# A change to a kernel

A Trainium2 kernel in Tile. Each change is traced through the code before it is run; then its result is given, and at the end why.

## The inputs

From the reference program:

~~~python
D_MODEL = 1024
BATCH = 1
SEQ = 256
DEPTH = 1
SB_HEADS = 8
SB_HEAD_DIM = 64
SB_WIDTH = SB_HEADS * SB_HEAD_DIM
SB_BLOCK = 128
GLA_HEADS = 4
GLA_DK = 64
GLA_DV = 128
GLA_KW = GLA_HEADS * GLA_DK
GLA_VW = GLA_HEADS * GLA_DV
GLA_RANK = 16
GLA_TAU = 16.0
GLA_CHUNK = 64
D_FF = 2816
CONV_WIDTH = 3
EPS = 1e-6
IN_SIZES = (SB_WIDTH, SB_WIDTH, SB_WIDTH,
            GLA_KW, GLA_KW, GLA_VW, GLA_VW,
            GLA_RANK,
            D_MODEL, D_MODEL)
IN_TOTAL = sum(IN_SIZES)
D_POOL = D_MODEL // 2
POOL_WINDOWS = (2, 4, 8, 16)
N_POOL_GROUPS = len(POOL_WINDOWS)
POOL_GROUP_DIM = D_POOL // N_POOL_GROUPS
V_HEAD_DIM = 64
N_HEADS = (D_MODEL // 2) // V_HEAD_DIM
D_ATTN = N_HEADS * V_HEAD_DIM
D_MIX = D_POOL + D_ATTN
QK_NOPE_DIM = 64
QK_ROPE_DIM = 32
QK_DIM = QK_NOPE_DIM + QK_ROPE_DIM
Q_LORA_RANK = D_MODEL // 4
KV_LORA_RANK = D_MODEL // 8
ROPE_THETA = 10000.0
Q_BLOCK = 128
D_IN_PROJ = D_POOL + Q_LORA_RANK + KV_LORA_RANK + QK_ROPE_DIM
N_EXPERTS = 32
def setup_inputs(seed=0):
    out = dict(first_inputs(seed))
    for name, value in second_inputs(seed + 1).items():
        if name != "x":
            out[name + "_2"] = value
    return out
def setup_inputs(seed=0):
    import zlib
    import numpy as np
    out = dict(_drawn_inputs(seed))
    spreads = {}
    factors = {'b_gate': 2.955, 'conv_b': 3.005, 'b_gate_up_2': 8.0, 'b_down_2': 8.0, 'b_router_2': 3.091}
    for name, (base, spread) in spreads.items():
        noise = np.random.default_rng([zlib.crc32(name.encode()), seed]).standard_normal(out[name].shape)
        drawn = base * np.exp(spread * noise) if base else spread * noise
        out[name] = __import__('jax').numpy.asarray(drawn.astype(out[name].dtype))
    for name, factor in factors.items():
        out[name] = (out[name] * factor).astype(out[name].dtype)
    return out
~~~

## The kernel

This version passes the check below. Parts that the changes do not touch are left out, as marked.

~~~python
from contextlib import ExitStack
import numpy as np
import concourse.bass as bass
import concourse.tile as tile
from concourse import mybir
F32 = mybir.dt.float32
F32R = mybir.dt.float32r
BF16 = mybir.dt.bfloat16
I32 = mybir.dt.int32
U32 = mybir.dt.uint32
AF = mybir.ActivationFunctionType
OP = mybir.AluOpType
AX = mybir.AxisListType
PSUM = bass.MemoryType.PSUM
PE = mybir.EngineType.PE
P = 128
T = 256
D = 1024
DC = 8
NF = 22
NE = 32
CAP = 64
EPS = 1e-6
NEG = -1.0e30
RING_A = 3
RING_B = 2
RING_C = 5
RING = RING_A + RING_B + RING_C
QSCALE = 96.0 ** -0.5
ALPHA = 1.702
LIMIT = 7.0
VEC = {}
_n = 0
for _name, _w in (("norm_mix", 8), ("b_gate", 16), ("gla_norm", 4), ("norm_ffn", 8), ("conv_w", 66),
                  ("conv_b", 22), ("norm_final", 8), ("attn_norm", 8), ("b_pool", 4), ("pool_scale", 4),
                  ("q_a", 2), ("kv_a", 1), ("out_pool", 4), ("out_attn", 4)):
    VEC[_name] = (_n, _n + _w)
    _n += _w
NVEC = _n
CST = {}
_n = 0
for _name, _w in (("suf", 128), ("ugla", 128), ("sbmask", 128), ("mlamask", 128), ("glamask", 128),
                  ("invcnt", 64), ("rope", 8), ("ksel", 64)):
    CST[_name] = (_n, _n + _w)
    _n += _w
# ... lines 46 to 52 stand in the diff
TWO_PI = 6.283185307179586
MAGIC = 12582912.0
PI_LO = 3.1415925
TWO_PI_PARTS = (6.28125, 0.0019350051879882812, 3.0199159795074593e-07)
W_IN_ORDER = (("gqk", 1536), ("gv", 2048), ("sbq", 0), ("sbk", 512), ("sbv", 1024), ("gr", 2560),
              ("gs0", 3088), ("gs1", 3600), ("gg0", 4112), ("gg1", 4624))
def constants():
    i = np.arange(P)
    c = np.zeros((P, NCST), np.float32)
# ... lines 62 to 64 left out
    put("suf", np.where(i[:, None] >= i[None, :], -1.0, 0.0))
    same = (i[:, None] // 64) == (i[None, :] // 64)
    put("ugla", np.where(same & (i[:, None] <= i[None, :]), 1.0 / 16.0, 0.0))
    put("sbmask", np.where(i[:, None] < i[None, :], 0.0, NEG))
    put("mlamask", np.where(i[None, :] <= i[:, None], 0.0, NEG))
    put("glamask", np.where(same & (i[:, None] <= i[None, :]), 1.0, 0.0))
    t = np.arange(16)
    put("invcnt", np.concatenate([1.0 / np.minimum(t + 1, w) for w in (2, 4, 8, 16)])[None, :])
    r = np.zeros((P, 8), np.float32)
    half = 16
    inv = (np.float32(10000.0) ** (-np.arange(half, dtype=np.float32) / np.float32(half))).astype(np.float32)
    for p in range(P):
        j = p % 32
        r[p, 0] = inv[j % 16]
        cos = (p // 32) % 2 == 0
        r[p, 1] = -1.0 if cos else 0.0
        r[p, 2] = np.float32(np.pi / 2) if cos else 0.0
        r[p, 3] = 0.0 if cos else (-1.0 if j < 16 else 1.0)
    put("rope", r)
# ... lines 84 to 90 stand in the diff
    return c, d
def layout(inp):
    a = {k: np.asarray(v) for k, v in inp.items()}
    o = {}
    o["xT"] = a["x"][0].T.reshape(DC, P, T).transpose(1, 0, 2)
    col = lambda v: np.asarray(v).reshape(-1, P).T
    vec = np.zeros((P, NVEC), np.float32)
    for name, v in (("norm_mix", a["norm_mix_g"]), ("b_gate", a["b_gate"]), ("gla_norm", a["gla_norm_g"]),
# ... lines 99 to 107 left out
    kp = lambda m: m.reshape(-1, P, m.shape[-1]).transpose(1, 0, 2)
    o["wga"] = kp(w[:, 3072:3088])
    o["win"] = np.stack([kp(w[:, s:s + 512]) for _, s in W_IN_ORDER])
    o["wau"] = a["w_alpha_up"][0]
    o["bal"] = a["b_alpha"]
    o["wbr"] = np.stack([kp(a["w_branch_sb"][0]), kp(a["w_branch_gla"][0])])
    o["wout"] = np.stack([kp(a["w_out"][0][:, s:s + 512]) for s in (0, 512)])
    wf = a["w_ffn_in"][0]
    o["wfi"] = np.stack([kp(np.concatenate([wf[:, b:b + 128] for b in
# ... lines 117 to 121 left out
    o["win2"] = np.stack([kp(np.concatenate([w2[:, 512:896]] + [kr, kr[:, 16:], kr[:, :16]] * 2, 1)), kp(w2[:, :512])])
    wq = a["w_q_b_2"][0].reshape(256, 8, 96)
    o["wq"] = kp(np.concatenate([wq, wq[:, :, 80:96], wq[:, :, 64:80]], 2).reshape(256, 1024))
    wkv = a["w_kv_b_2"][0].reshape(128, 8, 128)
    o["wkv"] = np.concatenate([wkv[:, :, :64].reshape(128, 512), wkv[:, :, 64:].reshape(128, 512)], 1)
    o["wpool"] = a["w_pool_2"][0].transpose(1, 0, 2)
    o["pos"] = a["positions_2"]
    o["wo2"] = kp(a["w_out_2"][0])
    o["gffn"] = col(a["g_ffn_norm_2"])
    o["gfin"] = a["g_final_2"].reshape(1, D)
    o["wr"] = kp(a["w_router_2"][0])
    o["br"] = a["b_router_2"]
    wgu = a["w_gate_up_2"][0].reshape(NE, 2, 4, P, 2, D)
# ... lines 135 to 140 stand in the diff
def build(nc, tc, a, out, dump=lambda name, ap: None, upto=99):
    ctx = ExitStack()
    mm = nc.tensor.matmul
    act = nc.scalar.activation
    vtt = nc.vector.tensor_tensor
    vts = nc.vector.tensor_scalar
    stt = nc.vector.scalar_tensor_tensor
    with ctx:
# ... lines 149 to 156 stand in the diff
        mmp = fenter(tc.tile_pool(name="mm", bufs=4, space=PSUM))
        hl = fenter(tc.tile_pool(name="hl", side="right", bufs=3))
        fc = fenter(tc.tile_pool(name="fc", side="right", bufs=1))
# ... lines 160 to 168 stand in the diff
        def load(pool, name, shape, ap, dt=F32, eng=None):
            t = pool.tile(shape, dt, name=name)
# ... lines 171 to 187 stand in the diff
        xs = ExitStack()
        xp = xs.enter_context(tc.tile_pool(name="xp", side="right", bufs=1))
        xT = xp.tile([P, DC, T], F32, name="xT")
        for c in range(2):
            nc.sync.dma_start(out=xT[:, 4 * c:4 * c + 4, :], in_=a["xT"][:, 4 * c:4 * c + 4, :])
        vecs = load(fc, "vecs", [P, NVEC], a["vecs"])
        cst2 = load(cp, "cst2", [P, NCS2], a["cst2"])
        gf2 = load(cp, "gf2", [P, DC], a["gffn"])
        cst = load(fc, "cst", [P, NCST], a["cst"])
# ... lines 197 to 202 left out
        def const2(name):
            s, e = CS2[name]
            return cst2[:, s:e]
        ident = const2("ident")
        ones = cp.tile([P, P], F32, name="ones")
        nc.vector.memset(ones, 1.0)
        nones = fc.tile([P, P], F32, name="nones")
        nc.vector.memset(nones, -1.0)
        def rstd(ps, n, name):
# ... lines 212 to 214 left out
            vts(u, ps, 1.0 / n, EPS, op0=OP.mult, op1=OP.add)
            act(l, u, AF.Ln)
            act(y, l, AF.Exp, scale=-0.5)
            vtt(l, y, y, op=OP.mult)
            vtt(l, l, u, op=OP.mult)
            vts(l, l, -0.5, 1.5, op0=OP.mult, op1=OP.add)
            vtt(y, y, l, op=OP.mult)
            return y
        def split(src, n, name="", pool=None):
# ... lines 224 to 226 left out
            act(hi, src, AF.Copy)
            vtt(lo, src, hi[:].bitcast(F32), op=OP.subtract)
            return hi, lo
        def split3(src, k, n):
# ... lines 231 to 234 left out
            act(hv, src, AF.Copy)
            vtt(lv, src, hv.bitcast(F32), op=OP.subtract)
            return hv, lv
        def unit_b(ps, hv, lv, xh, xl, nk, start=True, stop=True):
            for k in range(nk):
                mm(ps, hv[:, k, :], xh[:, k, :], start=start and k == 0, stop=False, skip_group_check=True)
                mm(ps, hv[:, k, :], xl[:, k, :], start=False, stop=False, skip_group_check=True)
            for k in range(nk):
                mm(ps, lv[:, k, :], xh[:, k, :], start=False, stop=stop and k == nk - 1, skip_group_check=True)
        def tile_b(w, nk, xh, xl, evac, units=4):
            wv = w[:, :nk * units * 128].rearrange("p (k n) -> p k n", k=nk)
            per = 1024 // (nk * 128)
            ps = None
            hv = lv = None
            for u in range(units):
                if u % per == 0:
                    hv, lv = split3(wv[:, :, u * 128:(u + per) * 128], nk, per * 128)
                if u % 2 == 0:
                    ps = bank(mmp, "mm")
                o = (u % per) * 128
# ... lines 255 to 259 left out
        def tile_a(w, xh, xl, evac):
            wv = w[:].rearrange("p (k n) -> p k n", k=DC)
            ps = [bank(mmp, "mm") for _ in range(2)]
            for u in range(4):
                hv, lv = split3(wv[:, 2 * u:2 * u + 2, :], 2, 512)
                for part in range(3):
                    for kk in range(2):
                        k = 2 * u + kk
                        for tt in range(2):
                            lhs = (xh, xl, xh)[part][:, k, tt * 128:(tt + 1) * 128]
                            mm(ps[tt], lhs, (hv, hv, lv)[part][:, kk, :], start=u == 0 and part == 0 and kk == 0,
                               stop=u == 3 and part == 2 and kk == 1)
# ... lines 272 to 285 left out
        def colsum(sq, nk, ps, start=True, stop=True):
# ... lines 287 to 305 left out
        ap1 = ats.enter_context(tc.tile_pool(name="ap1", side="right", bufs=1))
# ... lines 307 to 313 left out
        for j, (name, _) in enumerate(W_IN_ORDER):
# ... lines 315 to 337 left out
        def ev_cols(dst, j0, scale=None):
# ... lines 339 to 362 left out
        for tt in range(2):
# ... lines 364 to 369 left out
        act(t1, t1, AF.Exp, scale=-1.0)
        act(t1, t1, AF.Ln, bias=1.0)
# ... lines 372 to 389 left out
        vtt(fl(qd), fl(gq), e1, op=OP.mult)
        e2 = s2()
        act(e2, cumf, AF.Exp, scale=-1.0)
        vtt(fl(ki), fl(gk), e2, op=OP.mult)
# ... lines 394 to 398 left out
        vtt(fl(ke), fl(gk), e3, op=OP.mult)
        fill(fillers, 2)
        gm = ap1.tile([P, 1, 128], I32, name="gm")
# ... lines 402 to 405 left out
        for tt in range(2):
# ... lines 407 to 410 left out
        for par in range(2):
            for hh in range(2):
                for tt in range(2):
                    rows = slice(par * 64, par * 64 + 64)
# ... lines 415 to 441 left out
        og = [bank(aux, "aux") for _ in range(2)]
        for par in range(2):
            rows = slice(par * 64, par * 64 + 64)
# ... lines 445 to 468 left out
        act(gl, gl, AF.Exp, scale=-0.5)
# ... lines 470 to 478 left out
        def sb_z(h):
            rows = slice((h % 2) * 64, (h % 2) * 64 + 64)
            z = bank(aux, "aux")
            mm(z[:, 0:256], sbk[rows, h // 2, 0:128], sbq[rows, h // 2, :], start=True, stop=False,
               skip_group_check=True)
            mm(z[:, 256:384], sbk[rows, h // 2, 128:256], sbq[rows, h // 2, 128:256], start=False, stop=False,
               skip_group_check=True)
# ... lines 486 to 502 left out
        def sb_o(h, w, ops):
            o = ops[(h % 2) * 64:(h % 2) * 64 + 64, 0:256]
            mm(o, sbv[:, 0, h * 64:(h + 1) * 64], w[:, 0:256], start=True, stop=False, skip_group_check=True)
            mm(o[:, 128:256], sbv[:, 1, h * 64:(h + 1) * 64], w[:, 256:384], start=False, stop=True,
               skip_group_check=True)
# ... lines 508 to 524 left out
        for i, _ in enumerate(sb()):
            fill(fillers, 2 if i % 3 else 1)
        while fillers:
            fill(fillers, 1)
        dump("osb", sh[:].bitcast(F32))
        table("silu_and_others")
        posi = ap1.tile([P, T], I32, name="posi")
        nc.gpsimd.dma_start(out=posi, in_=a["pos"].to_broadcast([P, T]))
# ... lines 533 to 540 left out
        gts(kk, kk, MAGIC, None, op0=OP.subtract)
        for cpi in TWO_PI_PARTS:
            stt(ang, kk, -cpi, ang, op0=OP.mult, op1=OP.add)
        vts(ang, ang, PI_LO, -PI_LO, op0=OP.min, op1=OP.max)
        act(kk, ang, AF.Abs)
        vts(kk, kk, rope[:, 1:2], rope[:, 2:3], op0=OP.mult, op1=OP.add)
        stt(ang, ang, rope[:, 3:4], kk, op0=OP.mult, op1=OP.add)
        vts(ang, ang, PI_LO, -PI_LO, op0=OP.min, op1=OP.max)
        act(cs, ang, AF.Sin)
        bg2 = fc.tile([P, 16], F32, name="bg2")
        vts(bg2, vec("b_gate", 0, 16), 0.5, None, op0=OP.mult)
# ... lines 552 to 556 left out
        for h in range(4):
            o = gl[:, h % 2, (h // 2) * 256:(h // 2 + 1) * 256]
            stt(o, o, vec("gla_norm", h), gr[:, h, :], op0=OP.mult, op1=OP.mult)
        gow = gl[:].rearrange("p a (b t) -> p b a t", b=2)
        for b in range(2):
            act(gh[:, 2 * b:2 * b + 2, :], gow[:, b, :, :], AF.Copy)
            vtt(glo[:, 2 * b:2 * b + 2, :], gow[:, b, :, :], gh[:, 2 * b:2 * b + 2, :].bitcast(F32), op=OP.subtract)
        dump("ogla", gh.bitcast(F32))
        for g in range(8):
            for q in (g, g + 8):
                act(gates[:, q, :], gates[:, q, :], AF.Tanh, scale=0.5, bias=bg2[:, q:q + 1])
# ... lines 568 to 571 left out
        for c2 in range(4):
            hs = [split3(v[:, :, c2 * 256:(c2 + 1) * 256], 4, 256) for v in wv]
            pb = [bank(mmp, "mm") for _ in range(2)]
            for b, (xa, xb) in enumerate(((sh, sl), (gh, glo))):
# ... lines 576 to 581 left out
            stt(ya, gates[:, c:c + 2, :].rearrange("p k t -> p (k t)"), 1.0, pb[0], op0=OP.add, op1=OP.mult)
            stt(yb, gates[:, 8 + c:10 + c, :].rearrange("p k t -> p (k t)"), 1.0, pb[1], op0=OP.add, op1=OP.mult)
            nc.gpsimd.tensor_tensor(ya, ya, yb, op=OP.add)
            act(yh[:, c:c + 2, :].rearrange("p k t -> p (k t)"), ya, AF.Copy)
            vtt(yl[:, c:c + 2, :].rearrange("p k t -> p (k t)"), ya,
                yh[:, c:c + 2, :].rearrange("p k t -> p (k t)").bitcast(F32), op=OP.subtract)
# ... lines 588 to 592 left out
        def ev_out(t0):
            def f(j, ps):
                c = 4 * t0 + 2 * j
                stt(x1[:, c:c + 2, :].rearrange("p k t -> p (k t)"), ps, 0.5,
                    xT[:, c:c + 2, :].rearrange("p k t -> p (k t)"), op0=OP.mult, op1=OP.add)
                q = tp.tile([P, 2, T], F32, name="t3")
                act(q, x1[:, c:c + 2, :], AF.Square)
                for i in range(2):
                    vts(fg[:, c + i, :], x1[:, c + i, :], vec("norm_ffn", c + i), None, op0=OP.mult)
                act(fh[:, c:c + 2, :], fg[:, c:c + 2, :], AF.Copy)
                vtt(flo[:, c:c + 2, :], fg[:, c:c + 2, :], fh[:, c:c + 2, :].bitcast(F32), op=OP.subtract)
                colsum(q, 2, st[:, :T], start=c == 0, stop=c == 6)
            return f
        for j in range(2):
            run(tile_b(wload(a["wout"][j].rearrange("p k n -> p (k n)")), DC, yh, yl, ev_out(j)))
        dump("x1", x1)
# ... lines 609 to 616 stand in the diff
        apad = [tp.tile([P, T + 2], F32, name="apad%d" % i, bufs=1) for i in range(2)]
        for t in apad:
            nc.vector.memset(t[:, 0:2], 0.0)
        actq = {}
        def ffn_pair(j, hv, lv):
            ps = bank(mmp, "mm")
            unit_b(ps[:, 0:T], hv[0], lv[0], fh, flo, DC)
            unit_b(ps[:, T:2 * T], hv[1], lv[1], fh, flo, DC)
            ap = apad[j % 2]
            vtt(ap[:, 2:T + 2], ps[:, 0:T], rf, op=OP.mult)
            g = tp.tile([P, T], F32, name="ffg")
            vtt(g, ps[:, T:2 * T], rf, op=OP.mult)
            b = tp.tile([P, T], F32, name="ffb")
            nc.gpsimd.tensor_scalar(b, ap[:, 0:T], vec("conv_w", j), vec("conv_b", j), op0=OP.mult, op1=OP.add)
            stt(b, ap[:, 1:T + 1], vec("conv_w", 22 + j), b, op0=OP.mult, op1=OP.add)
            stt(b, ap[:, 2:T + 2], vec("conv_w", 44 + j), b, op0=OP.mult, op1=OP.add)
# ... lines 633 to 636 left out
            act(hi, g, AF.Copy)
            vtt(lo, g, hi[:].bitcast(F32), op=OP.subtract)
            actq[j] = (hi, lo)
        def ffn_out(k, hv, lv, cs=range(8), first=False, last=False):
            hi, lo = actq[k]
            for c in cs:
# ... lines 643 to 645 left out
                mm(o, w1, hi, start=first and c % 2 == 0, stop=False, skip_group_check=True)
                mm(o, w1, lo, start=False, stop=False, skip_group_check=True)
                mm(o, w2, hi, start=False, stop=last, skip_group_check=True)
        wo = {}
        done = 0
        for j in range(11):
# ... lines 652 to 659 left out
            for i in range(2):
                hv, lv = zip(*[split3(wv[:, :, (2 * i + s) * 128:(2 * i + s + 1) * 128], DC, 128) for s in range(2)])
# ... lines 662 to 666 left out
        while done < NF - 2:
# ... lines 668 to 679 left out
        bX = enter(tc.tile_pool(name="bX", side="left", bufs=1))
        bx = ExitStack()
        b2x = bx.enter_context(tc.tile_pool(name="b2x", side="left", bufs=1))
        X = bX.tile([P, DC, T], F32, name="X")
# ... lines 684 to 688 left out
        for c in range(DC):
            hc = h2[:, c, :]
            act(vh[:, c, :], hc, AF.Copy, scale=gfa[:, c:c + 1])
            stt(vl[:, c, :], hc, gfa[:, c:c + 1], vh[:, c, :].bitcast(F32), op0=OP.mult, op1=OP.subtract)
# ... lines 693 to 695 left out
            act(q[:, 1, c % 2, :], hc, AF.Square, scale=vec("norm_final", c))
            if c % 2 == 1:
                q_ = tp.tile([P, 2, T], F32, name="nsa", bufs=2)
                vtt(q_, q[:, :, 0, :], q[:, :, 1, :], op=OP.add)
                mm(st, ones, q_[:].rearrange("p a t -> p (a t)"), start=c == 1, stop=c == DC - 1)
# ... lines 701 to 709 left out
        act(f12(y12), f12(y12), AF.Exp, scale=-0.5)
# ... lines 711 to 720 left out
        b2 = front.enter_context(tc.tile_pool(name="b2", side="right", bufs=1))
# ... lines 722 to 729 left out
        wexp = [eload(i) for i in range(RING_A + RING_B)]
# ... lines 731 to 751 left out
        ra = b2.tile([P, 2, T], F32, name="pt", bufs=2)
        rb = b2.tile([P, 2, T], F32, name="pt", bufs=2)
# ... lines 754 to 756 left out
        act(rb, rb, AF.Exp, scale=-0.5)
# ... lines 758 to 776 left out
        ps = bank(mmp, "mm")
# ... lines 778 to 791 left out
        for tt in range(2):
# ... lines 793 to 854 left out
        def mla_t(pr):
            ps = bank(mmp, "mm")
            for i in range(3):
                nc.tensor.transpose(ps[:, i * 128:(i + 1) * 128], pr[:, i * 128:(i + 1) * 128], ident)
            pt = b2.tile([P, 384], F32, name="pt", bufs=2)
            nc.scalar.copy(pt, ps[:, 0:384])
            return pt
        def mla_o(p, pts):
            ops = bank(mmp, "mm")
            for st_ in range(2):
                for i in range(2):
                    h = 2 * p + i
                    o = ops[i * 64:i * 64 + 64, 128 * st_:256]
                    mm(o, V[:, st_, h * 64:(h + 1) * 64], pts[i][:, 256 * st_:256 + 128 * st_], start=st_ == 0,
                       stop=st_ == 1, skip_group_check=True)
            act(q3[:, p, :], ops[:, 0:T], AF.Square)
            act(mh[:, 4 + p, :], ops[:, 0:T], AF.Copy, scale=vec("out_attn", p))
            stt(ml[:, 4 + p, :], ops[:, 0:T], vec("out_attn", p), mh[:, 4 + p, :].bitcast(F32),
                op0=OP.mult, op1=OP.subtract)
        def heads():
            prs, pts = {}, {}
            for i in range(8 + 4):
# ... lines 877 to 879 left out
                if 0 <= i - 2 < 8:
                    pts[i - 2] = mla_t(prs.pop(i - 2))
                    yield
                if i >= 4 and i % 2 == 0:
                    mla_o((i - 4) // 2, [pts.pop(i - 4), pts.pop(i - 3)])
                    yield
        yb = [[bank(aux, "aux") for _ in range(2)] for _ in range(2)]
        def out_part(half, ys, first):
            for k in range(4):
                kc = 4 * half + k
                hi, lo = split(wo2[half][:, k * 1024:(k + 1) * 1024], 1024)
                for tt in range(2):
                    s_ = slice(tt * 128, (tt + 1) * 128)
                    for nh in range(2):
                        n_ = slice(nh * 512, (nh + 1) * 512)
                        for part in range(3):
                            mm(ys[tt][nh], (mh, ml, mh)[part][:, kc, s_], (hi, hi, lo)[part][:, n_],
                               start=first and k == 0 and part == 0, stop=k == 3 and part == 2, skip_group_check=True)
                    yield
        def residual():
            for tt in range(2):
                for c in range(DC):
                    mm(yb[tt][c // 4][:, (c % 4) * 128:(c % 4 + 1) * 128], X[:, c, tt * 128:(tt + 1) * 128], ident,
                       start=c % 4 == 0, stop=False, skip_group_check=True)
# ... lines 904 to 908 left out
        for _ in hd:
# ... lines 910 to 917 left out
        x2m = bX.tile([P, 2, D], F32, name="X")
        x2 = x2m
        for tt in range(2):
            for nh in range(2):
                nc.scalar.copy(x2[:, tt, nh * 512:(nh + 1) * 512], yb[tt][nh])
        ya = [[bank(aux, "aux") for _ in range(2)] for _ in range(2)]
        op1 = out_part(1, ya, True)
        for _ in range(3):
            next(op1)
        sta = bank(mmp, "mm")
        for tt in range(2):
            for c in range(4):
                mm(sta[:, tt:tt + 1], q3[:, c, tt * 128:(tt + 1) * 128], ones[:, 0:1], start=c == 0, stop=c == 3)
        run(op1)
        rt_ = b2.tile([P, 2], F32, name="rt_")
        vts(rt_, sta[:, 0:2], 1.0 / 512, EPS, op0=OP.mult, op1=OP.add)
        act(rt_, rt_, AF.Ln)
        act(rt_, rt_, AF.Exp, scale=-0.5)
        for tt in range(2):
            for nh in range(2):
                n_ = slice(nh * 512, (nh + 1) * 512)
                stt(x2m[:, tt, n_], ya[tt][nh], rt_[:, tt:tt + 1], x2[:, tt, n_], op0=OP.mult, op1=OP.add)
# ... lines 940 to 947 stand in the diff
        pm = rt.enter_context(tc.tile_pool(name="pm", bufs=4, space=PSUM))
        bgu = load(mo, "bgu", [P, 512], a["bgu"])
        bdn = load(mo, "bdn", [NE, D], a["bdn"])
        wexp += [eload(i) for i in range(RING_A + RING_B, RING)]
        def token_rstd(name, src, junk):
            ss = mo.tile([P, 2, 2], F32, name="ss")
            for tt in range(2):
                for nh in range(2):
                    act(junk, src(tt, nh), AF.Square, accum_out=ss[:, tt, nh:nh + 1])
            u = mo.tile([P, 2], F32, name="tr_u")
            l = mo.tile([P, 2], F32, name="tr_l")
            r = mo.tile([P, 2], F32, name=name)
            vtt(u, ss[:, :, 0], ss[:, :, 1], op=OP.add)
            vts(u, u, 1.0 / D, EPS, op0=OP.mult, op1=OP.add)
            act(l, u, AF.Ln)
            act(r, l, AF.Exp, scale=-0.5)
            vtt(l, r, r, op=OP.mult)
            vtt(l, l, u, op=OP.mult)
            vts(l, l, -0.5, 1.5, op0=OP.mult, op1=OP.add)
            vtt(r, r, l, op=OP.mult)
            return r
        hT = rp.tile([P, 2, DC, 128], F32, name="hT")
        lps = bank(pm, "pm")
        for tt in range(2):
            for nh in range(2):
                ps = bank(pm, "pm")
                for j in range(4):
                    nc.tensor.transpose(ps[:, j * 128:(j + 1) * 128],
                                        x2m[:, tt, nh * 512 + j * 128:nh * 512 + (j + 1) * 128], ident)
                o = hT[:, tt, 4 * nh:4 * nh + 4, :].rearrange("p a b -> p (a b)")
                (nc.scalar.copy if nh == 0 else nc.vector.tensor_copy)(o, ps)
        for tt in range(2):
            for c in range(DC):
                mm(lps[:, tt * NE:(tt + 1) * NE], hT[:, tt, c, :], wr[:, c, :], start=c == 0, stop=c == DC - 1)
        y = [[bank(aux, "aux") for _ in range(2)] for _ in range(2)]
        for tt in range(2):
            for nh in range(2):
                mm(y[tt][nh], ident, x2m[:, tt, nh * 512:(nh + 1) * 512], start=True, stop=False, skip_group_check=True)
        rm = token_rstd("rm", lambda tt, nh: x2m[:, tt, nh * 512:(nh + 1) * 512],
                        rp.tile([P, 512], F32, name="junk"))
        lg = rp.tile([P, 2, NE], F32, name="lg")
        for tt in range(2):
            stt(lg[:, tt, :], lps[:, tt * NE:(tt + 1) * NE], rm[:, tt:tt + 1], br, op0=OP.mult, op1=OP.add)
        dump("lg", lg)
        mx = rp.tile([P, 2, 8], F32, name="rmx")
        ix = rp.tile([P, 2, 8], U32, name="rix")
        ixf = rp.tile([P, 2, 4], F32, name="rixf")
        g4 = rp.tile([P, 2, 4], F32, name="g4")
        gs = rp.tile([P, 2], F32, name="gs")
        for tt in range(2):
            nc.vector.max(mx[:, tt, :], lg[:, tt, :])
            nc.vector.max_index(ix[:, tt, :], mx[:, tt, :], lg[:, tt, :])
            vts(g4[:, tt, :], mx[:, tt, 0:4], mx[:, tt, 0:1], None, op0=OP.subtract)
            act(g4[:, tt, :], g4[:, tt, :], AF.Exp, accum_out=gs[:, tt:tt + 1])
        nc.vector.reciprocal(gs, gs)
        nc.vector.tensor_copy(ixf, ix[:, :, 0:4])
        vtt(g4, g4, gs[:].unsqueeze(2).to_broadcast([P, 2, 4]), op=OP.mult)
        oh = rp.tile([P, 8, NE], F32, name="roh")
        og = rp.tile([P, 8, NE], F32, name="rog")
        flat8 = lambda t: t[:].rearrange("p a b -> p (a b)").unsqueeze(2).to_broadcast([P, 8, NE])
        vtt(oh, const2("iota32").unsqueeze(1).to_broadcast([P, 8, NE]), flat8(ixf), op=OP.is_equal)
        vtt(og, oh, flat8(g4), op=OP.mult)
        M = rp.tile([P, 2, NE], F32, name="M")
        G = mo.tile([P, 2, NE], F32, name="G")
        nc.vector.tensor_reduce(M, oh[:].rearrange("p (t k) e -> p t e k", t=2), axis=AX.X, op=OP.add)
        nc.vector.tensor_reduce(G, og[:].rearrange("p (t k) e -> p t e k", t=2), axis=AX.X, op=OP.add)
        ps = bank(pm, "pm")
        uex = const2("uex")
        mm(ps[:, 0:32], uex, M[:, 0, :], start=True, stop=True)
        mm(ps[:, 32:64], ones, M[:, 0, :], start=True, stop=False)
        mm(ps[:, 32:64], uex, M[:, 1, :], start=False, stop=True)
        mm(ps[:, 64:96], ones, M[:, 0, :], start=True, stop=False)
        mm(ps[:, 64:96], ones, M[:, 1, :], start=False, stop=True)
# ... lines 1021 to 1075 stand in the diff
                    mm(gu[i][hf * 64:hf * 64 + 64, :], ident[q:q + 32, q + e:q + e + 1].to_broadcast([32, CAP]),
                       bgu[q:q + 32, :], start=True, stop=False, skip_group_check=True)
                for k in range(DC):
                    for hf in range(2):
# ... lines 1080 to 1158 stand in the diff
    nc = _bacc.Bacc("TRN2", target_bir_lowering=False, num_devices=1)
    arrays = layout(inputs)
    a = {k: nc.dram_tensor("in_" + k, v.shape, mybir.dt.from_np(v.dtype), kind="ExternalInput").ap()
         for k, v in arrays.items()}
    out = nc.dram_tensor("out_0", (1, T, D), F32, kind="ExternalOutput").ap()
    with tile.TileContext(nc) as tc:
        build(nc, tc, a, out)
    r = _run(nc, [{"in_" + k: v for k, v in arrays.items()}], core_ids=[0])
    return r.results[0]["out_0"]
~~~

## The check

Each version is built for the chip and then run in the instruction-level simulator with its race detector on. The run must end, and the outputs must be finite and agree with the reference within bounds. A version can fail by a data race, a semaphore race, a deadlock, NaN or inf, wrong values, a read of memory that it has not written, or a refusal by the build. The simulator fills memory that was never written with NaN and refuses most reads of bytes that still belong to an earlier tile. Tile gives a tile its slot at its first write; tiles of one tag take their slots in the order in which the code first writes them, while other ready work may be reordered; a deadlock over slots is found when the kernel is built.

## Change 1, to the kernel above

~~~diff
--- before.py
+++ after.py
@@ -46,7 +46,7 @@
 NCST = _n
 CS2 = {}
 _n = 0
-for _name, _w in (("ident", 128), ("uex", 128), ("iota", 128), ("iota32", 32), ("pow2", 32)):
+for _name, _w in (("ident", 128), ("uex", 128), ("iota", 256), ("iota32", 32), ("pow2", 32)):
     CS2[_name] = (_n, _n + _w)
     _n += _w
 NCS2 = _n
@@ -84,7 +84,7 @@
     put("ksel", np.where((i[:, None] < 64) & (i[:, None] % 32 == np.arange(64)[None, :] % 32), 1.0, 0.0))
     d = np.zeros((P, NCS2), np.float32)
     for name, v in (("ident", np.eye(P)), ("uex", np.where(i[:, None] < i[None, :], 1.0, 0.0)),
-                    ("iota", (i % CAP + 1)[None, :]), ("iota32", np.arange(32)[None, :]),
+                    ("iota", (np.arange(4 * CAP) + 1)[None, :]), ("iota32", np.arange(32)[None, :]),
                     ("pow2", 2.0 ** (np.arange(32) % 16)[None, :])):
         a, b = CS2[name]
         d[:, a:b] = v
@@ -135,6 +135,7 @@
     wdn = a["w_down_2"][0].reshape(NE, 1, 2, 4, P, D)
     o["wexp"] = np.concatenate([wgu.transpose(0, 4, 1, 3, 2, 5).reshape(NE, 4, P, 4096),
                                 wdn.transpose(0, 1, 2, 4, 3, 5).reshape(NE, 2, P, 4096)], 1)
+    o["wexp"][NE - 1, 4:6] = wdn[NE - 1, 0].reshape(2, 4, P, 2, 512).transpose(3, 2, 0, 1, 4).reshape(2, P, 4096)
     o["bgu"] = a["b_gate_up_2"][0].reshape(NE, 4, 512).transpose(1, 0, 2).reshape(P, 512)
     o["bdn"] = a["b_down_2"][0]
     return {k: np.ascontiguousarray(v) for k, v in o.items()}
@@ -149,8 +150,7 @@
         enter = ctx.enter_context
         enter(tc.manual_schedule(engines={PE, mybir.EngineType.SP}))
         cp = enter(tc.tile_pool(name="cp", bufs=1))
-        rings = [(enter(tc.tile_pool(name="ra", bufs=RING_A)), RING_A)]
-        slot = [0]
+        ring = [enter(tc.tile_pool(name="ra", bufs=RING_A))] * RING_A
         aux = enter(tc.tile_pool(name="aux", bufs=4, space=PSUM))
         front = ExitStack()
         fenter = front.enter_context
@@ -160,9 +160,10 @@
         rs = fenter(tc.tile_pool(name="rs", side="right", bufs=1))
         phase = ExitStack()
         ctx.push(phase)
-        def table(name):
+        def table(name, after=None):
             phase.close()
-            pre = tc.keep_in_program_order(nc.scalar.preload_act_table_set(name))
+            with tc.issue_after(after.ins) if after else ExitStack():
+                pre = tc.keep_in_program_order(nc.scalar.preload_act_table_set(name))
             phase.enter_context(tc.issue_after(pre.ins if hasattr(pre, "ins") else pre))
         LNEXP = "natural_log_exp_and_others"
         table(LNEXP)
@@ -171,17 +172,17 @@
             (eng or nc.sync).dma_start(out=t, in_=ap)
             return t
         def ring_tile():
-            slots = [r for r, k in rings for _ in range(k)]
-            t = slots[slot[0] % len(slots)].tile([P, 4096], F32, name="w")
-            slot[0] += 1
-            return t
+            ring.append(ring.pop(0))
+            return ring[-1].tile([P, 4096], F32, name="w")
         def wload(ap, n=4096):
             t = ring_tile()
             nc.sync.dma_start(out=t[:, :n], in_=ap)
             return t
         def eload(i):
             t = ring_tile()
-            nc.sync.dma_start(out=t, in_=a["wexp"][i // 6, i % 6])
+            cuts = (0, 4096) if i < 6 * NE - 4 else (0, 2048, 4096) if i < 6 * NE - 1 else (0, 2048, 3072, 4096)
+            for p, q in zip(cuts, cuts[1:]):
+                nc.sync.dma_start(out=t[:, p:q], in_=a["wexp"][i // 6, i % 6, :, p:q])
             return t
         def bank(pool, name):
             return pool.tile([P, 512], F32, name=name)
@@ -609,8 +610,7 @@
         table(LNEXP)
         rf = rstd(st[:, :T], D, "rf")
         ats.close()
-        rings.append((enter(tc.tile_pool(name="rb", side="left", bufs=RING_B)), RING_B))
-        slot[0] = 0
+        ring.extend([enter(tc.tile_pool(name="rb", side="left", bufs=RING_B))] * RING_B)
         tp = xs.enter_context(tc.tile_pool(name="fp", side="right", bufs=2))
         table("gelu_apprx_tanh_and_others")
         acc = [bank(aux, "aux") for _ in range(4)]
@@ -940,8 +940,7 @@
         dump("x2", x2m)
         bx.close()
         front.close()
-        rings.append((enter(tc.tile_pool(name="rc", side="left", bufs=RING_C)), RING_C))
-        slot[0] = RING_A + RING_B
+        ring[:0] = [enter(tc.tile_pool(name="rc", side="left", bufs=RING_C))] * RING_C
         mo = enter(tc.tile_pool(name="mo", side="right", bufs=1))
         rt = ExitStack()
         rp = rt.enter_context(tc.tile_pool(name="rp", side="right", bufs=1))
@@ -1021,55 +1020,53 @@
         pos = mo.tile([P, 2, NE], F32, name="pos1")
         stt(pos[:].rearrange("p a e -> p (a e)"), ps[:, 0:64], 1.0, M[:].rearrange("p a e -> p (a e)"),
             op0=OP.add, op1=OP.mult)
-        cnt = mo.tile([1, NE], I32, name="cnt")
-        extra = mo.tile([1, NE], I32, name="extra")
-        cf = mo.tile([1, NE], F32, name="cf")
-        over = mo.tile([1, 2], F32, name="over")
-        word = mo.tile([1, 2], I32, name="word")
-        vts(cf, ps[0:1, 64:96], float(CAP), None, op0=OP.is_gt)
-        vtt(cf, cf, const2("pow2")[0:1, :], op=OP.mult)
-        nc.vector.tensor_reduce(over, cf[:].rearrange("p (a b) -> p a b", a=2), axis=AX.X, op=OP.add)
+        cf = mo.tile([1, 3, NE], F32, name="cf")
+        over = mo.tile([1, 6], F32, name="over")
+        word = mo.tile([1, 6], I32, name="word")
+        for b in range(3):
+            stt(cf[:, b, :], ps[0:1, 64:96], float((b + 1) * CAP), const2("pow2")[0:1, :], op0=OP.is_gt, op1=OP.mult)
+        nc.vector.tensor_reduce(over, cf[:].rearrange("p b (h e) -> p (b h) e", h=2), axis=AX.X, op=OP.add)
         nc.vector.tensor_copy(word, over)
-        cx = mo.tile([1, NE], F32, name="cx")
-        vts(cx, ps[0:1, 64:96], 1.0, -1.0, op0=OP.max, op1=OP.add)
-        nc.vector.tensor_copy(cnt, cx)
-        vts(extra, cnt, 6, None, op0=OP.arith_shift_right)
-        gt = mo.tile([NE, 2, 128], F32, name="gt")
-        ps = bank(pm, "pm")
-        for tt in range(2):
-            nc.tensor.transpose(ps[0:NE, tt * 128:(tt + 1) * 128], G[:, tt, :], ident)
-        nc.scalar.copy(gt[:].rearrange("p a b -> p (a b)"), ps[0:NE, 0:256])
         rt.close()
-        wk = enter(tc.tile_pool(name="wk", side="right", bufs=2))
+        wk = enter(tc.tile_pool(name="wk", side="right", bufs=1))
         wi = enter(tc.tile_pool(name="wi", side="right", bufs=1))
         pgu = enter(tc.tile_pool(name="pgu", bufs=1, space=PSUM))
         pg = enter(tc.tile_pool(name="pg", bufs=2, space=PSUM))
         iota = const2("iota")
-        _, words = nc.values_load_multi_w_load_instructions(word, min_val=0, max_val=65535)
-        def prep_expert(e, pcol, wk):
-            oh = wk.tile([P, 2, CAP], F32, name="oh")
-            og = wk.tile([P, 2, 2 * CAP], F32, name="og")
-            for tt in range(2):
-                nc.gpsimd.tensor_scalar(oh[:, tt, :], iota[:, 0:CAP], pcol(tt), rm[:, tt:tt + 1], op0=OP.is_equal, op1=OP.mult)
-                nc.gpsimd.tensor_scalar(og[:, tt, :], iota, pcol(tt), G[:, tt, e:e + 1], op0=OP.is_equal, op1=OP.mult)
-            xps = bank(pg, "tr")
-            for c in range(DC):
+        stash = [wi.tile([P, 512], F32, name="um%d" % i) for i in range(3)]
+        for t in stash:
+            nc.gpsimd.memset(t, 0.0)
+        for nh in range(2):
+            nc.sync.dma_start(out=stash[nh][0:1, :], in_=a["gfin"][:, nh * 512:(nh + 1) * 512])
+        def onehots(es, scale, name, block=0):
+            t = wk.tile([P, 2, len(es) * CAP], F32, name=name)
+            for i, e in enumerate(es):
                 for tt in range(2):
-                    mm(xps[:, c * CAP:(c + 1) * CAP], x2m[:, tt, c * 128:(c + 1) * 128], oh[:, tt, :],
-                       start=tt == 0, stop=tt == 1)
-            xg = wk.tile([P, DC, CAP], F32, name="xg")
-            vtt(xg, xps[:].rearrange("p (a b) -> p a b", a=DC), gf2[:].unsqueeze(2).to_broadcast([P, DC, CAP]), op=OP.mult)
+                    nc.gpsimd.tensor_scalar(t[:, tt, i * CAP:(i + 1) * CAP], iota[:, block * CAP:(block + 1) * CAP],
+                                            pos[:, tt, e:e + 1], scale(e, tt), op0=OP.is_equal, op1=OP.mult)
+            return t
+        def rcol(e, tt):
+            return rm[:, tt:tt + 1]
+        def gcol(e, tt):
+            return G[:, tt, e:e + 1]
+        def gather(xg, oh, n, part):
+            per = 512 // n
+            ps = bank(pg, "tr")
+            for j in range(per):
+                for tt in range(2):
+                    c = part * per + j
+                    mm(ps[:, j * n:(j + 1) * n], x2m[:, tt, c * 128:(c + 1) * 128], oh[:, tt, :], start=tt == 0,
+                       stop=tt == 1)
+            cs_ = slice(part * per, (part + 1) * per)
+            vtt(xg[:, cs_, :], ps[:].rearrange("p (a b) -> p a b", a=per),
+                gf2[:, cs_].unsqueeze(2).to_broadcast([P, per, n]), op=OP.mult)
+        def scatter(og, ot):
             ops = bank(pg, "tr")
             for tt in range(2):
                 nc.tensor.transpose(ops[:, tt * 128:(tt + 1) * 128], og[:, tt, :], ident)
-            ot = wk.tile([P, T], F32, name="ot")
             nc.scalar.copy(ot, ops[:, 0:T])
-            return xg, ot
-        def hidden(e, xg, wg, wu):
+        def hidden(e, xg, wg, wu, um):
             gu = [bank(pgu, "g"), bank(pgu, "u")]
-            gm = wk.tile([P, 512], F32, name="gm", bufs=1)
-            sg = wk.tile([P, 512], F32, name="sg", bufs=1)
-            um = wk.tile([P, 512], F32, name="um", bufs=1)
             for i, ws in enumerate((wg, wu)):
                 for hf in range(2):
                     q = 32 * (2 * i + hf)
@@ -1080,79 +1077,185 @@
                         mm(gu[i][hf * 64:hf * 64 + 64, :], xg[:, k, :],
                            ws[k // 4][:, (k % 4) * D + hf * 512:(k % 4) * D + (hf + 1) * 512],
                            start=False, stop=k == DC - 1, skip_group_check=True)
+                t = wk.tile([P, 512], F32, name="sg")
                 if i == 0:
-                    vts(gm, gu[0], LIMIT, None, op0=OP.min)
-                    act(sg, gm, AF.Sigmoid, scale=ALPHA)
-                    vtt(gm, gm, sg, op=OP.mult)
-            vts(um, gu[1], LIMIT, -LIMIT, op0=OP.min, op1=OP.max)
-            stt(um, um, 1.0, gm, op0=OP.add, op1=OP.mult)
-            return um
-        def down(um, wd, wd_pool):
-            tps = bank(pg, "tr")
+                    vts(um, gu[0], LIMIT, None, op0=OP.min)
+                    act(t, um, AF.Sigmoid, scale=ALPHA)
+                    vtt(um, um, t, op=OP.mult)
+                else:
+                    vts(t, gu[1], LIMIT, -LIMIT, op0=OP.min, op1=OP.max)
+                    stt(um, t, 1.0, um, op0=OP.add, op1=OP.mult)
+        def turn(um, at=None):
+            ps = bank(pg, "tr")
             for j in range(4):
-                nc.tensor.transpose(tps[:, j * 128:(j + 1) * 128], um[:, j * 128:(j + 1) * 128], ident)
-            at = wk.tile([P, 4, 2, CAP], F32, name="at", bufs=1)
-            nc.scalar.copy(at[:].rearrange("p a b c -> p (a b c)"), tps)
-            dps = bank(pg, "tr")
+                nc.tensor.transpose(ps[:, j * 128:(j + 1) * 128], um[:, j * 128:(j + 1) * 128], ident)
+            if at is None:
+                at = wk.tile([P, 4, 2, CAP], F32, name="sg")
+            nc.scalar.copy(at[:], ps[:].rearrange("p (a b c) -> p a b c", a=4, b=2))
+            return at
+        def down(at, wd):
+            ps = bank(pg, "tr")
             for k in range(DC):
                 for dh in range(2):
-                    mm(dps[dh * 64:dh * 64 + 64, :], at[:, k % 4, k // 4, :],
+                    mm(ps[dh * 64:dh * 64 + 64, :], at[:, k % 4, k // 4, :],
                        wd[k // 4][:, (k % 4) * D + dh * 512:(k % 4) * D + (dh + 1) * 512],
                        start=k == 0, stop=k == DC - 1, skip_group_check=True)
-            ds = wd_pool.tile([P, 512], F32, name="ds")
-            nc.scalar.copy(ds, dps)
-            return ds
-        def combine(ot, ds):
-            for tt in range(2):
-                for dh in range(2):
-                    r_ = slice(dh * 64, dh * 64 + 64)
-                    mm(y[tt][dh], ot[r_, tt * 128:(tt + 1) * 128], ds[r_, :], start=False, stop=False,
-                       skip_group_check=True)
-        def overflow(e, weights):
-            with tc.If(((words[e // 16] >> (e % 16)) & 1) > 0, preferred_fallthrough_block=False):
-                wg, wu, wd = weights()
-                ext = nc.values_load(extra[0:1, e:e + 1], min_val=0, max_val=3)
-                po = wi.tile([P, 2], F32, name="po")
-                nc.vector.tensor_copy(po, pos[:, :, e])
-                with tc.For_i(0, ext, 1):
-                    vts(po, po, float(CAP), None, op0=OP.subtract)
-                    xg_, ot_ = prep_expert(e, lambda tt: po[:, tt:tt + 1], wi)
-                    combine(ot_, down(hidden(e, xg_, wg, wu), wd, wi))
-        nxt = prep_expert(0, lambda tt: pos[:, tt, 0:1], wk)
+            return ps
+        def down_half(at, wdh):
+            ps = bank(pg, "tr")
+            for k in range(DC):
+                r_ = slice((k % 2) * 64, (k % 2) * 64 + 64)
+                mm(ps[r_, :], at[:, k % 4, k // 4, :], wdh[:, k * 512:(k + 1) * 512], start=k < 2, stop=k >= DC - 2,
+                   skip_group_check=True)
+            return ps
+        def over_if(e, block):
+            w = words[2 * (block - 1) + e // 16]
+            return tc.If(((w >> (e % 16)) & 1) > 0, preferred_fallthrough_block=False)
+        def over_hidden(e, wg, wu, oh, block=1, check=True):
+            with over_if(e, block) if check else ExitStack():
+                oh_ = onehots([e], rcol, "ohy", block) if oh is None else oh
+                xg_ = wi.tile([P, DC, CAP], F32, name="xgx")
+                gather(xg_, oh_, CAP, 0)
+                hidden(e, xg_, wg, wu, stash[block - 1])
+                if block < 3:
+                    over_hidden(e, wg, wu, None, block + 1)
+        def over_down(e, wd, block=1, check=True):
+            with over_if(e, block) if check else ExitStack():
+                ot_ = wi.tile([P, T], F32, name="otx")
+                scatter(onehots([e, e], gcol, "og", block), ot_)
+                st_ = stash[block - 1]
+                at_ = turn(st_)
+                for dh, ps in enumerate(down_half(at_, w) for w in wd) if e == NE - 1 else ((None, down(at_, wd)),):
+                    nc.scalar.copy(st_, ps)
+                    for tt in range(2):
+                        for d_ in range(2) if dh is None else (dh,):
+                            r_ = slice(d_ * 64, d_ * 64 + 64) if dh is None else slice(0, 128)
+                            mm(y[tt][d_], ot_[r_, tt * 128:(tt + 1) * 128], st_[r_, :], start=False, stop=False,
+                               skip_group_check=True)
+                if block < 3:
+                    over_down(e, wd, block + 1)
+        def pair_onehots(e):
+            return onehots([e, e + 1], rcol, "oh"), onehots([e, e + 1], gcol, "og")
+        def combine(ot, ds, tt, rows=slice(0, 128), halves=(0, 1)):
+            for dh in halves:
+                mm(y[tt][dh], ot[rows, tt * 128:(tt + 1) * 128], ds[rows, dh * 512:(dh + 1) * 512], start=False,
+                   stop=False, skip_group_check=True)
+        def xg_tile():
+            return wk.tile([P, DC, 2 * CAP], F32, name="xg")
+        def ot_tile():
+            return wk.tile([P, T], F32, name="ot", bufs=2)
+        oh, og = pair_onehots(0)
+        xg = xg_tile()
+        for part in range(2):
+            gather(xg, oh, 2 * CAP, part)
+        ot = ot_tile()
+        scatter(og, ot)
+        gt = wi.tile([P, T], F32, name="otx")
+        ps = bank(pg, "tr")
+        for tt in range(2):
+            nc.tensor.transpose(ps[0:NE, tt * 128:(tt + 1) * 128], G[:, tt, :], ident)
+        nc.scalar.copy(gt[0:NE, :], ps[0:NE, 0:T])
+        words = None
         pend = None
         for e in range(NE):
             while len(wexp) < 6 * e + 6:
                 wexp.append(eload(len(wexp)))
             wg, wu, wd = (wexp[6 * e + 2 * i:6 * e + 2 * i + 2] for i in range(3))
-            xg, ot = nxt
-            um = hidden(e, xg, wg, wu)
-            if e + 1 < NE:
-                nxt = prep_expert(e + 1, lambda tt: pos[:, tt, e + 1:e + 2], wk)
-            if pend is not None:
-                combine(*pend)
-            else:
+            odd = e % 2
+            um = wk.tile([P, 512], F32, name="um")
+            if e > 0:
+                ohx = onehots([e], rcol, "ohx", 1)
+            hidden(e, xg[:, :, odd * CAP:(odd + 1) * CAP], wg, wu, um)
+            if e == 0:
                 for tt in range(2):
                     for nh in range(2):
-                        mm(y[tt][nh], gt[:, tt, :], bdn[:, nh * 512:(nh + 1) * 512], start=False, stop=False,
+                        mm(y[tt][nh], gt[0:NE, tt * 128:(tt + 1) * 128], bdn[:, nh * 512:(nh + 1) * 512], start=False, stop=False,
                            skip_group_check=True)
-            pend = (ot, down(um, wd, wk))
-            while len(wexp) < min(6 * e + RING, 6 * NE):
+                gfin = mo.tile([P, D], F32, name="bdn")
+                for nh in range(2):
+                    ps = bank(pg, "tr")
+                    mm(ps, ones[0:1, :], stash[nh][0:1, :], start=True, stop=True)
+                    nc.scalar.copy(gfin[:, nh * 512:(nh + 1) * 512], ps)
+                _, words = nc.values_load_multi_w_load_instructions(word, min_val=0, max_val=65535)
+            if e == NE - 1:
+                with over_if(e, 1):
+                    over_hidden(e, wg, wu, ohx, check=False)
+                    over_down(e, wd, check=False)
+            elif e > 0:
+                over_hidden(e, wg, wu, ohx)
+            while len(wexp) < min(6 * e + 4 + RING, 6 * NE):
                 wexp.append(eload(len(wexp)))
-            if e > 0:
-                overflow(e, lambda: (wg, wu, wd))
-        combine(*pend)
-        def again():
-            w = [eload(i) for i in range(6)]
-            return w[0:2], w[2:4], w[4:6]
-        overflow(0, again)
-        gfin = ring_tile()[:, 0:D]
-        nc.sync.dma_start(out=gfin, in_=a["gfin"].to_broadcast([P, D]))
-        r = token_rstd("rfin", lambda tt, nh: y[tt][nh], wk.tile([P, 512], F32, name="sg", bufs=1))
-        for tt in range(2):
+            if e == 0:
+                at = turn(um)
+            elif not odd:
+                combine(*pend, 0)
+                at = turn(um)
+                combine(*pend, 1)
+            elif e + 1 < NE:
+                oh, og = pair_onehots(e + 1)
+                xg = xg_tile()
+                gather(xg, oh, 2 * CAP, 0)
+                at = turn(um)
+                gather(xg, oh, 2 * CAP, 1)
+                ot_next = ot_tile()
+                scatter(og, ot_next)
+            else:
+                combine(ot, ds, 0, slice(0, 64))
+                at = turn(um, wk.tile([P, 4, 2, 2 * CAP], F32, name="xg")[:, :, :, 0:CAP])
+                combine(ot, ds, 1, slice(0, 64))
+                ot_last = ot_tile()
+                scatter(onehots([e, e], gcol, "og"), ot_last)
+            if not odd:
+                ds = wk.tile([P, D], F32, name="ds")
+            if e < NE - 1:
+                ps = down(at, wd)
+                for dh in range(2):
+                    nc.scalar.copy(ds[odd * 64:odd * 64 + 64, dh * 512:(dh + 1) * 512], ps[dh * 64:dh * 64 + 64, :])
+            if 0 < e < NE - 1:
+                over_down(e, wd)
+            if e == NE - 2:
+                with over_if(0, 1):
+                    w = [eload(i) for i in range(4)]
+                    over_hidden(0, w[0:2], w[2:4], None, check=False)
+                    for i in range(2):
+                        nc.sync.dma_start(out=w[i], in_=a["wexp"][0, 4 + i])
+                    over_down(0, w[0:2], check=False)
+            while len(wexp) < min(6 * e + 6 + RING, 6 * NE):
+                wexp.append(eload(len(wexp)))
+            if odd and e + 1 < NE:
+                pend = (ot, ds)
+                ot = ot_next
+        ds = wk.tile([P, D], F32, name="ds")
+        ss = mo.tile([P, 2, 2], F32, name="ss")
+        junk = wk.tile([P, 512], F32, name="sg")
+        res = [[stash[0], stash[2]], [stash[1], wk.tile([P, 512], F32, name="um")]]
+        table(LNEXP, nc.scalar.copy(ds[:, 0:512], down_half(at, wd[0])))
+        ps = down_half(at, wd[1])
+        nc.scalar.copy(ds[:, 512:768], ps[:, 0:256])
+        nc.vector.tensor_copy(ds[:, 768:1024], ps[:, 256:512])
+        for tt in range(2):
+            combine(ot_last, ds, tt, halves=(0,))
+            act(junk, y[tt][0], AF.Square, accum_out=ss[:, tt, 0:1])
+            vtt(res[tt][0], y[tt][0], gfin[:, 0:512], op=OP.mult)
+        for tt in range(2):
+            combine(ot_last, ds, tt, halves=(1,))
+        u, b, r, l = (mo.tile([P, 2], F32, name=n) for n in ("fin_u", "fin_b", "fin_r", "fin_l"))
+        vts(b, ss[:, :, 0], 1.0 / D, EPS, op0=OP.mult, op1=OP.add)
+        for tt in range(2):
+            c = slice(tt, tt + 1)
+            act(junk, y[tt][1], AF.Square, accum_out=ss[:, tt, 1:2])
+            act(l[:, c], ss[:, tt, 1:2], AF.Ln, scale=1.0 / D, bias=b[:, c])
+            act(r[:, c], l[:, c], AF.Exp, scale=-0.5)
+            stt(u[:, c], ss[:, tt, 1:2], 1.0 / D, b[:, c], op0=OP.mult, op1=OP.add)
+            stt(u[:, c], r[:, c], u[:, c], r[:, c], op0=OP.mult, op1=OP.mult)
+            vts(u[:, c], u[:, c], -0.5, 1.5, op0=OP.mult, op1=OP.add)
+            vtt(r[:, c], r[:, c], u[:, c], op=OP.mult)
+        rf = [r[:, tt:tt + 1] for tt in range(2)]
+        for tt in range(2):
+            act(res[tt][0], res[tt][0], AF.Copy, scale=rf[tt])
+            stt(res[tt][1], y[tt][1], rf[tt], gfin[:, 512:1024], op0=OP.mult, op1=OP.mult)
             for nh in range(2):
-                o = wk.tile([P, 512], F32, name=("gm", "um")[nh], bufs=1)
-                stt(o, y[tt][nh], r[:, tt:tt + 1], gfin[:, nh * 512:(nh + 1) * 512], op0=OP.mult, op1=OP.mult)
-                nc.sync.dma_start(out=out[0, tt * 128:(tt + 1) * 128, nh * 512:(nh + 1) * 512], in_=o)
+                nc.sync.dma_start(out=out[0, tt * 128:(tt + 1) * 128, nh * 512:(nh + 1) * 512], in_=res[tt][nh])
 def kernel(**inputs):
     import concourse.bacc as _bacc
     from concourse.bass_utils import run_bass_kernel_spmd as _run
~~~

### Trace

1. Inventory, in diff order.
- `iota` grows from 128 to 256 columns with values 1..256, so `cst2` gains 512 B.
- `wexp[31,4:6]` gets a new host layout.
- `ring` is one rotating list instead of `rings` plus `slot`.
- `table` gains `after`, and `eload` may cut a tile into 2 or 3 DMAs.
- Counting gives `cf [1,3,32]`, `over` and `word [1,6]`. `cnt`, `extra`, `cx` and the `For_i` go.
- `wk` drops to bufs=1. `stash` (um0..um2) is added in `wi`.
- `onehots`, `gather`, `scatter`, `hidden`, `turn`, `down`, `down_half`, `over_hidden` and `over_down` replace the old helpers.
- Experts go in pairs (`xg`, `ot`, `ds` of 128 rows), the last expert has its own path, expert 0's overflow moves to e=30, and the final norm is rewritten.

2. Ring. Does tile n+10 take tile n's slot? `ring.extend` gives ra,ra,ra,rb,rb when the first three entries are identical. Five `eload`s rotate a five-entry list back to its start, so `ring[0]` is the pool of `wexp[0]`. `ring[:0] = [rc]*5` sends tiles 5..9 to rc, then tile 10 meets the pool of tile 0. Each pool is used in order, so the mapping holds.

3. Load order on SP. At trip e, 6e+10 tiles are loaded. After `hidden` and `over_hidden` the loop loads up to 6e+14, which needs the slots of 6e..6e+3 (wg, wu), whose last readers are already traced. After `over_down` it reaches 6e+16, over the wd slots. At e=0 there is no overflow reader. At e=30 the first loop reaches 192, with 190 and 191 over 180 and 181. No load stands ahead of a reader it needs.

4. Expert 0 at e=30. Live ring tiles are 182..191. The four `eload`s take 182..185, which belong to expert 30 and were last read by `down(30)` and `over_down(30)`. Expert 31 holds 186..191, untouched. Then `w[0]` and `w[1]` are refilled with rows 4 and 5 of expert 0, in the ordinary layout that `down` expects. The refill follows the hidden matmuls through tracked dependencies.

5. Overflow words. `cf[:, b, :]` is (count > 64(b+1)) times 2^(e%16). The rearrangement puts block b, half h at 2b+h, and the reader uses `2 * (block - 1) + e // 16`. A sum is at most 65535, exact in fp32. Blocks 1..3 use iota columns 64..255, values 65..256. With T=256 no count exceeds that. Unselected tokens have pos 0, which no iota value matches.

6. Gather. For a pair n=128, per=4: parts 0 and 1 cover c=0..7. For overflow n=64, per=8, part 0 covers all. Each `start=True` clears bank bits, but earlier column groups are already complete, and the Trainium skill's PSUM page says only bits are cleared, not data.

7. Pair buffers. At e=0, `ds` rows 0:64 are written from both halves of `ps`; at e=1, rows 64:128. Each is a one-input ScalarE copy with start partitions at 0 or 64, shifted where `dh` and `odd` differ. `pend=(ot,ds)` after e=1 is combined at e=2 before the new `ds`. `ot` has two slots: at e=3 the third tile takes the one released at e=2. At e=31 only rows 0:64 of `ds` are read, which `down(30)` wrote. `ot_last` takes the slot of the pair (28,29), released at e=30.

8. Does bufs=1 close a cycle? `sg` goes: t for gate, t for up, then `at`. The next user is either an overflow block after `down(at)` or the next `hidden`. At e=31 the overflow runs before `turn(um)`, and `at` goes into the `xg` slot, last read by `hidden(31)`; `junk` can take `sg` while `at` lives. `um` is read by `turn` before the next `um`. `oh` and `og` are consumed before a tile of the same tag is written. `ohx` is written before its trip's `If`. Every wait points backwards.

9. PSUM tags. aux 4, pgu g and u, pg 2 make 8 banks. `tr` alternates gather, turn, gather, scatter, down, each emptied by a VectorE or ScalarE read traced before the second next user. This closes.

10. Last expert layout. `reshape(2,4,P,2,512).transpose(3,2,0,1,4)` gives (dh, P, a, b, 512), so column block k=4a+b matches `wdh[:, k*512:...]` with `at[:, k % 4, k // 4, :]`. Even k accumulate in partitions 0:64, odd in 64:128. k=0 and k=1 each have `start`, in different quadrants, so neither clears the other (the skill's zero region is per bank and quadrant). `onehots([e, e])` repeats the weights in both halves, and the K=128 combine sums the two partial results. `over_down(31)` uses the same rule with rows 0:128; other experts use 64-row halves per dh.

11. Stash. Who writes it before `over_down` reads it? The `If` with the same word bit, in `over_hidden`, fills all 128×512; a memset also covers it beforehand. `gfin` rows arrive in stash[0] and stash[1] by DMA after the memset and are read by the K=1 matmuls at e=0, before any overflow. `gfin` then takes the `bdn` tag, after the bias matmuls read `bdn`. `gt` holds rows 0:32 of `otx` and is read only there, before the next `otx`.

12. Space at the end. wk: oh 1024, og 1024, ohx 512, ohy 512, um 2048, sg 2048, xg 4096, ot 2048, ds 4096 = 17408 B. wi: 6144+1024+2048 = 9216 B. Total 26624 B. The old pair was 21504 + 6688 = 28192 B, and `gt` (1024) leaves `mo` as well. `cst2` adds 512, so this phase shrinks. The front phase grows by 512 B and its total cannot be formed from the printed lines.

13. Final norm. b = ss0/D+EPS, l = Ln(ss1/D+b), r = exp(-l/2), u = r·r·(ss1/D+b), and r gets the factor 1.5−u/2. `ss` columns are all written before use. `res` tiles are stash[0], stash[2], stash[1] and a new `um`, each fully written, all past their readers. The ACT and VectorE reads of `y[tt][0]` share a bank; they are two engines on one tensor, which Tile serialises. The preload follows the `ds` copy, which depends on `um` and so on every Sigmoid of expert 31; `Copy` appears in every table set by the skill's activation page.

14. Weighing. The riskiest new access is expert 0's reload inside the `If` at e=30, closed by the count of 192 tiles, which leaves exactly slots 182..185 free. What stays open is the 512 B in the front phase and the builder's handling of nested `If`s. No fault was traced, so a pass is forecast.

Verdict before the run: it passes the check (chance of passing: 82 in 100).

### Result

The version passed the check.

## Why change 1 passed

A near version deadlocked:

~~~text
DeadlockException: Deadlock detected!
Tile w_22257 (needed by I-22242, BassTileConditionalBlock from kernel.py::1216) is waiting for a slot of tag 'w' (without tag= or offset=, a tile's tag is its name) of pool 'ra' (bufs=3); all of that tag's slots are held by w_21642, w_22224, w_22227.
If the tiles on a line above must be live at the same time, raise bufs= for their tag or give some of them another tag.
  line 1274, in kernel: with tile.TileContext(nc) as tc:
~~~

From that version to this one (the hunks that bear on the fault; 2 others are left out):

~~~diff
--- before.py
+++ after.py
@@ -1213,11 +1206,4 @@
                 ot_last = ot_tile()
                 scatter(onehots([e, e], gcol, "og"), ot_last)
-            if e == NE - 2:
-                with over_if(0, 1):
-                    w = [eload(i) for i in range(4)]
-                    over_hidden(0, w[0:2], w[2:4], None, check=False)
-                    for i in range(2):
-                        nc.sync.dma_start(out=w[i], in_=a["wexp"][0, 4 + i])
-                    over_down(0, w[0:2], check=False)
             if not odd:
                 ds = wk.tile([P, D], F32, name="ds")
@@ -1228,4 +1214,11 @@
             if 0 < e < NE - 1:
                 over_down(e, wd)
+            if e == NE - 2:
+                with over_if(0, 1):
+                    w = [eload(i) for i in range(4)]
+                    over_hidden(0, w[0:2], w[2:4], None, check=False)
+                    for i in range(2):
+                        nc.sync.dma_start(out=w[i], in_=a["wexp"][0, 4 + i])
+                    over_down(0, w[0:2], check=False)
             while len(wexp) < min(6 * e + 6 + RING, 6 * NE):
                 wexp.append(eload(len(wexp)))
~~~

The most fragile place is expert 0's overflow reload at e=30. By then 192 tiles are loaded, and the ring's ten slots hold tiles 182..191. Expert 30 owns 180..185: `wg` is 180 and 181, `wu` is 182 and 183, `wd` is 184 and 185. `w = [eload(i) for i in range(4)]` therefore takes the slots of 182..185, two of them `wd` slots.

In the passing version the block stands after `ps = down(at, wd)` and `over_down(e, wd)`, so every reader of `wd` precedes it.

The near version had the same `if e == NE - 2:` block before that call. The conditional is scheduled as one unit, so its tiles waited for slots whose release needed `down(30)`, which came after the block in the written order of the manually scheduled TensorE. The message reports the wait, not its reason, for pool 'ra': w_22257, needed by the TileConditionalBlock I-22242, waits while w_21642, w_22224 and w_22227 hold all three slots. Likely w_21642 is a `wd` tile of expert 30 and the other two are 190 and 191; the message does not name them so.

The rule that a tile needs a free slot at its first write comes from the check's description, and the cycle from the code and the message. Two further hunks of the near diff are not printed; the message concerns only tag 'w'. No program came of the near version; the passing version on a chip is not run.

The trace in hindsight. The forecast was right. Steps 3 and 4 found the decisive slots, but the reason given for safety was incomplete. Step 4 is false in saying 182..185 "were last read by `down(30)` and `over_down(30)`": 182 and 183 are `wu`, last read by `hidden(30)` or `over_hidden(30)`; only 184 and 185 are `wd`. Step 14 is false in "closed by the count of 192 tiles, which leaves exactly slots 182..185 free": the near version has the same count and deadlocked. The position after `down(at, wd)` and `over_down(e, wd)` frees 184 and 185. Step 13 is too wide in "which depends on `um` and so on every Sigmoid of expert 31": the Sigmoids of `over_hidden(31)` feed `stash`, not `um`, and the `ds` copy stands after them because the conditional block precedes `turn(um)` on the manually scheduled TensorE. The byte sums of step 12 recount correctly. The pass settles, for the checker, the 512 B in the front phase and the builder's handling of nested `If`s. The front-phase space rested on left-out lines.

To carry over. When a reload inside a conditional block borrows slots of a full ring, list which tile each load displaces and check that every reader of that tile is traced before the block; a correct slot count does not show this.
